# A change to a kernel

A Trainium2 kernel in raw Bass. Each change is traced through the code before it is run; then its result is given, and at the end why.

## The inputs

From the reference program:

~~~python
D_MODEL = 2048
BATCH = 1
SEQ = 256
DEPTH = 1
MLA_HEADS = 8
MLA_Q_RANK = 512
MLA_KV_RANK = 256
MLA_NOPE_DIM = 128
MLA_ROPE_DIM = 64
MLA_QK_DIM = MLA_NOPE_DIM + MLA_ROPE_DIM
MLA_V_DIM = 128
MLA_WIDTH = MLA_HEADS * MLA_V_DIM
ROPE_THETA = 10000.0
Q_BLOCK = 128
NEG_INF = -1e30
GLA_HEADS = 4
GLA_VALUE_DIM = D_MODEL // 2
GLA_KEY_DIM = GLA_VALUE_DIM // 2
GLA_HEAD_K = GLA_KEY_DIM // GLA_HEADS
GLA_HEAD_V = GLA_VALUE_DIM // GLA_HEADS
GLA_GATE_RANK = 16
GLA_GATE_TAU = 16.0
GLA_CHUNK = 64
MIX_WIDTH = MLA_WIDTH + GLA_VALUE_DIM
IN_SPLITS = (MLA_Q_RANK, MLA_KV_RANK, MLA_ROPE_DIM,
             GLA_KEY_DIM, GLA_KEY_DIM, GLA_VALUE_DIM, GLA_GATE_RANK, GLA_VALUE_DIM)
IN_COLS = sum(IN_SPLITS)
D_FF = -(-8 * D_MODEL // (3 * 256)) * 256
N_MOD = 6
RMS_EPS = 1e-6
N_MEM = 256
NSA_HEADS = 16
NSA_GROUPS = 4
NSA_HPG = NSA_HEADS // NSA_GROUPS
HEAD_DIM = 64
NSA_WIDTH = NSA_HEADS * HEAD_DIM
KV_WIDTH = NSA_GROUPS * HEAD_DIM
CMP_LEN = 32
CMP_STRIDE = 16
def setup_inputs(seed=0):
    out = dict(first_inputs(seed))
    for name, value in second_inputs(seed + 1).items():
        if name != "x":
            out[name + "_2"] = value
    return out
def setup_inputs(seed=0):
    import zlib
    import numpy as np
    out = dict(_drawn_inputs(seed))
    spreads = {}
    factors = {'g_pre_mix': 2.747,
     'g_post_mix': 4.431,
     'g_q': 8.0,
     'g_kv': 7.691,
     'g_gla': 15.135,
     'g_pre_ffn': 4.171,
     'g_post_ffn': 18.768,
     'rel_bias_2': 2.868,
     'ln_mix_pre_2': 4.563,
     'ln_mix_post_2': 4.875,
     'ln_x_pre_2': 5.249,
     'ln_x_post_2': 14.878,
     'ln_mem_2': 3.442,
     'ln_ffn_pre_2': 3.566,
     'ln_ffn_post_2': 17.056,
     'cmp_pe_2': 24.174,
     'pool_scale_2': 5.413}
    for name, (base, spread) in spreads.items():
        noise = np.random.default_rng([zlib.crc32(name.encode()), seed]).standard_normal(out[name].shape)
        drawn = base * np.exp(spread * noise) if base else spread * noise
        out[name] = __import__('jax').numpy.asarray(drawn.astype(out[name].dtype))
    for name, factor in factors.items():
        out[name] = (out[name] * factor).astype(out[name].dtype)
    return out
~~~

## The kernel

This version passes the check below. Parts that the changes do not touch are left out, as marked.

~~~python
from contextlib import ExitStack, contextmanager
import numpy as np
import concourse.bass as bass
from concourse import mybir
F32 = mybir.dt.float32
F32R = mybir.dt.float32r
I32 = mybir.dt.int32
U32 = mybir.dt.uint32
ACT = mybir.ActivationFunctionType
ALU = mybir.AluOpType
AX = mybir.AxisListType
P = 128
SEQ, D, RB = 256, 2048, 2
KT = D // P
EPS = 1e-6
NEG = -1e30
MH, QR, KVR, NOPE, ROPE, VD = 8, 512, 256, 128, 64, 128
QKD = NOPE + ROPE
HALF = ROPE // 2
GH, GK, GV, CH = 4, 128, 256, 64
# ... lines 21 to 29 left out
ZCH = [(Z_VG + 640, 400), (Z_QG, GKEY), (Z_KG, GKEY), (Z_VG, 320), (Z_VG + 320, 320), (0, 416), (416, 416), (Z_RG, 512), (Z_RG + 512, 512)]
ZN = len(ZCH)
NH, NG, HD = 16, 4, 64
HPG = NH // NG
KVW = NG * HD
CL, CS, CHID = 32, 16, 128
NCMP = (SEQ - CL) // CS + 1
# ... lines 37 to 52 left out
POOL_BANK = (2, 3, 6, 7)
# ... lines 54 to 56 left out
XH, XD = 4, 128
# ... lines 58 to 72 left out
C_ID, C_TRI, C_REV, C_ONE, C_FLIP, C_MASK, C_INVF = 0, 128, 256, 384, 512, 640, 1024
# ... lines 74 to 128 left out
        self.lin += linear
class Chain:
    def __init__(self, eng, sem):
        self.eng, self.sem, self.n = eng, sem, 0
    def __call__(self, ins):
# ... lines 134 to 140 stand in the diff
GAIN0 = {name: sum(m[1] for m in TURNS[:k] if m[2] == 1) for k, (name, _, _) in enumerate(TURNS)}
HI0 = {name: sum(m[1] * (2 if m[2] == 2 else 1) for m in TURNS[:k]) for k, (name, _, _) in enumerate(TURNS)}
WIDE = {name for name, n, _ in TURNS if n == 8}
LOW = {"cq", "ckv"}
GAINED = {name for name, _, kind in TURNS if kind == 1}
NORMS = ["x", "mem", "cq", "ckv", "o", "f1", "y1", "z2", "mix", "xq", "xo", "f2", "y2"]
POST = ["o", "y1", "mix", "xo", "y2"]
CHUNKS = [("xkv", 2), ("zin", ZN), ("uq", 3), ("uv", 2), ("wout", 4), ("zin2", 2 * Z2N), ("mix", 4), ("xq", 1), ("xo", 4)]
CHUNK0 = {name: sum(n for _, n in CHUNKS[:k]) for k, (name, _) in enumerate(CHUNKS)}
def turn_bank(name, b):
    if name in LOW:
        return 2 + (TURN0[name] + b) % 2
# ... lines 153 to 157 left out
def build(nc, A, out):
    ctx = ExitStack()
    with ctx:
        named = {}
        def S(name):
            if name not in named:
                named[name] = ctx.enter_context(nc.semaphore(name))
            return named[name]
# ... lines 166 to 170 left out
        def at(name, shape, offset, dt=F32):
            return nc.alloc_sbuf_tensor_at(name, shape, dt, offset=offset)
# ... lines 173 to 175 left out
        X = sb("X", [P, RB, D])
        xt0 = base[0]
        XTh = sb("XTh", [P, KT, SEQ], F32R)
        xt1 = base[0]
        XTl = sb("XTl", [P, KT, SEQ], F32R)
        xkT = sb("xkT", [P, XH, SEQ])
        xv = sb("xv", [P, RB, XH * XD])
        zb = base[0]
# ... lines 184 to 187 left out
        CON = sb("CON", [P, CONST_W])
        vT = sb("vT", [P, P])
        bT = sb("bT", [P, P])
        modA = sb("modA", [P, 4, KT])
        cT = sb("cT", [P, KT])
        nstat = sb("nstat", [P, len(NORMS), 3, RB])
        psq = sb("psq", [P, len(POST), RB, 4])
        eps = sb("eps", [P, 1])
        one = sb("one", [P, 1])
        mtmp = sb("mtmp", [P, KT])
        rooted = sb("rooted", [P, 1])
        xsq = sb("xsq", [P, RB, 4])
# ... lines 200 to 205 left out
        Z = at("Z", [P, RB, ZW], zb)
        Z2 = at("Z2", [P, RB, Z2W], zb)
        ROWB = at("ROWB", [P, RB, D], zb)
        MEM = at("MEM", [P, RB, D], xt0)
        XS = at("XS", [P, KT, SEQ], zb + 4 * 4096)
        HROW = at("HROW", [P, RB, 512], zb + 4 * 4096)
# ... lines 212 to 217 stand in the diff
        H2l = at("H2l", [P, 4, SEQ], zb + 4 * 7168, F32R)
        ACC = at("ACC", [P, D], zb + 4 * 13408)
        ACC2 = at("ACC2", [P, D], zb + 4 * 9216)
        JUNK2 = at("JUNK2", [P, D], zb + 4 * 11264)
        wgu = at("wgu", [GR + 1, GKEY], zb + 4 * 11264)
        aT = at("aT", [GR + 1, SEQ], zb + 4 * 12288)
        VROW = at("VROW", [P, P], zb + 4 * 12928)
        BROW = at("BROW", [P, P], zb + 4 * 13056)
        G = at("G", [P, D], misc)
        XN = at("XN", [P, RB, D], xt1)
        XG = at("XG", [P, KT, SEQ], xt1)
        MTh = at("MTh", [P, KT, SEQ], zb, F32R)
        MTl = at("MTl", [P, KT, SEQ], misc, F32R)
        assert xt1 - xt0 == 4 * 4096 and zb + 4 * 15360 <= misc
        PB = [ctx.enter_context(nc.psum_tensor(f"bank{b}", [P, 512], F32)) for b in range(8)]
        ident = CON[:, C_ID:C_ID + P]
# ... lines 234 to 240 left out
        V_PRE_MIX, V_PRE_FFN, V_LN_MIX, V_LN_X, V_LN_MEM, V_LN_FFN, V_C, V_GQ, V_GKV, V_PS = (
# ... lines 242 to 248 left out
        def f32(ap):
            return ap.bitcast(F32)
# ... lines 251 to 405 left out
            def ffn(gate, up, down, extra):
                def ada_row(q):
                    if extra and st.i is not None and st.praw == 16:
                        slab(W["w_ada"][:, bass.ds(st.i * 4 + q, 1), 5 * D:6 * D], (1, D), False)
                def part(w, j):
                    for s in range(4):
                        src = bass.ds(j * 512, 512) if st.i is not None else slice(j * 512, j * 512 + 512)
                        slab(W[w][:, 4 * s:4 * s + 4, src], (4, 512))
                def part_down(j):
                    for n in range(4):
                        src = bass.ds(j * 4, 4) if st.i is not None else slice(j * 4, j * 4 + 4)
                        slab(W[down][:, src, 512 * n:512 * n + 512], (4, 512))
                        if n % 2:
                            ada_row(2 + n // 2)
                part(gate, 0)
                part(up, 0)
                if extra:
                    bias_row(5)
                    sp.wait_ge(S("weighed"), 4 * RB)
                    load("post_in", G[:, :], A["g_post_ffn"].partition_broadcast(P))
                for first, last, per in ((0, FN_ADA, 16), (FN_ADA, FN - 2, 12)) if extra else ((0, FN - 2, 12),):
                    with sp.Fori(first, last) as i, st.loop(i, last - first, per, 12, first):
                        part(gate, i + 1)
                        ada_row(0)
                        part(up, i + 1)
                        ada_row(1)
                        part_down(i)
                part(gate, FN - 1)
                part(up, FN - 1)
                part_down(FN - 2)
                part_down(FN - 1)
# ... lines 437 to 497 left out
        def _(act):
            st = Slabs()
            def f(out_, in_, func, name, **kw):
                act.activation(out_, in_, func, **kw).then_inc(S(name), 1)
            def hi(width=2048):
                act.wait_ge(landed[st.raw % 4], st.landed())
                if st.lin >= 2:
                    act.wait_ge(slab_used, st.lins(-1))
                act.activation(wh[:, st.lin % 2, 0:width], raw[:, st.raw % 4, 0:width], ACT.Copy).then_inc(hi_made, 1)
                st.next()
# ... lines 508 to 539 left out
            def turn_hi(name, dst, k0=0, gain=None, between=None, groups=None):
                for b in groups or range(TURN_N[name]):
                    g = TURN0[name] + b
                    if between and b in (4, 6):
                        between()
                    if gain is not None:
                        act.wait_ge(S("turned"), g + 1)
                        for k in range(2):
                            kt = 2 * b + k
                            f(dst[:, k0 + kt, :], PB[turn_bank(name, b)][:, SEQ * k:SEQ * k + SEQ], ACT.Copy, "turn_hi",
                              scale=gain[:, kt:kt + 1])
                        continue
                    if name in GAINED:
                        act.wait_ge(S("gained"), GAIN0[name] + b + 1)
                        src = TMP[:, g % 2, :] if name != "x" else XS[:, 2 * b:2 * b + 2, :].rearrange("p t n -> p (t n)")
                    else:
                        act.wait_ge(S("turned"), g + 1)
                        src = PB[turn_bank(name, b)][:, :]
                    f(dst[:, k0 + 2 * b:k0 + 2 * b + 2, :].rearrange("p t n -> p (t n)"), src, ACT.Copy, "turn_hi")
                if between:
                    between()
# ... lines 561 to 710 left out
            for c in range(2):
                act.wait_ge(S("v_made"), c + 1) if c == 0 else act.wait_ge(slab_used, st.lins())
                for r in range(RB):
                    act.activation(vrow[:, r, 512 * c:512 * c + 512], PB[2 * ((CHUNK0["uv"] + c) % 2) + r][:, :],
                                   ACT.Copy).then_inc(chunk_out, 1)
            act.wait_ge(S("kr_turned"), 1)
            f(krT[:, :], PB[4][0:ROPE, 0:SEQ], ACT.Copy, "kr_out")
            for h in range(MH + 2):
# ... lines 719 to 725 left out
                if 0 <= g < MH:
                    act.wait_ge(S("maxed"), RB * (g + 1))
                    for r in range(RB):
                        part = prob[:, g % 2, P * r:P * (2 * r + 1)]
# ... lines 730 to 752 left out
            def chunk_left(name):
                act.wait_ge(S("weighed"), 4 * RB * (POST.index(name) + 1))
                act.activation(rooted[:, :], eps[:, :], ACT.Copy).then_inc(chunk_out, RB)
            turn_hi("o", XTh, between=ada_hi)
# ... lines 757 to 760 left out
                    if c and s == 0:
                        chunk_squared("o", "wout", c - 1, st.lin - 2)
            root_table()
            last_squared("o", "wout", st.lin - 1)
            post_root("o")
# ... lines 766 to 787 stand in the diff
                b0 = RB * FN * k
                def chunk(j):
                    for _ in range(0 if isinstance(j, int) and j == 0 else 3):
                        hi()
                    skip(st.praw == 16)
                    hi()
                    hi()
# ... lines 795 to 797 left out
                    for r in range(RB):
                        act.activation(SIL[:, r, :], PB[r][:, :], ACT.Silu,
                                       scale=nstat[:, NORMS.index(pre), 2, r:r + 1] if k else 1.0).then_inc(S("silu_out"), 1)
# ... lines 801 to 804 left out
                def hidden_hi(j, ht):
                    for b in range(2):
                        act.wait_ge(S("h_turned"), j * 2 + (b0 + b + 1))
                        act.activation(ht[:, 2 * b:2 * b + 2, :].rearrange("p t n -> p (t n)"), PB[4 + b][:, :],
                                       ACT.Copy).then_inc(S("hid_hi"), 1)
# ... lines 810 to 833 left out
            width = Z2_PARTS[0][1]
# ... lines 835 to 838 left out
            for c in range(4):
                for s in range(4):
# ... lines 841 to 844 left out
                    if (c, s) == (1, 0):
                        act.wait_ge(S("rooted_inv"), NORMS.index("z2") + 1)
# ... lines 847 to 850 left out
            first = st.lin - 2
            def z2_evac(n):
                part, k = n // Z2N, n % Z2N
                c0, width = Z2_PARTS[part]
                for r in range(RB):
                    act.wait_ge(S("first_row"), n - 3) if r == 0 else act.wait_ge(slab_used, first + 4 * (n - 3))
                    act.activation(Z2[:, r, c0 + width * k:c0 + width * k + width], PB[r][:, 0:width], ACT.Copy,
                                   scale=z2_scale(r)).then_inc(chunk_out, 1)
# ... lines 859 to 863 left out
            def probs(u):
                nk = P * (unit(u)[3] + 1)
                act.wait_ge(S("n_maxed"), u + 1)
                for b in range(2):
                    f(NSPROB(u % 4)[:, b * nk:b * nk + nk], NSPROB(u % 4)[:, b * nk:b * nk + nk], ACT.Exp, "n_exped",
                      bias=nst[:, u % 8, 0, b:b + 1], accum_out=nst[:, u % 8, 1, b + 1:b + 2])
# ... lines 870 to 966 left out
            act.wait_ge(S("rooted_inv"), NORMS.index("xq") + 1)
# ... lines 968 to 970 left out
            for b in range(2):
                act.wait_ge(S("xq_turned"), b + 1)
                f(xqT[:, 2 * b:2 * b + 2, :].rearrange("p h n -> p (h n)"), PB[6 + b][:, :], ACT.Copy, "xq_out",
                  scale=XD ** -0.5)
            for h in range(XH + 1):
                if h < XH:
                    act.wait_ge(S("x_maxed"), h + 1)
                    for r in range(RB):
                        if h >= 2:
                            act.wait_ge(S("xp_turned"), h - 1)
                        f(xp[:, h % 2, SEQ * r:SEQ * r + SEQ], PB[h % 2][:, SEQ * r:SEQ * r + SEQ], ACT.Exp, "x_exped",
                          bias=mst[:, h % 4, 0, r:r + 1], accum_out=mst[:, h % 4, 1, r:r + 1])
# ... lines 983 to 999 left out
        def _(pe):
            st = Slabs()
            def turn(name, src, ready, groups=None, after=None):
                ready()
                for b in groups or range(TURN_N[name]):
                    g = TURN0[name] + b
                    if name == "y":
                        pe.wait_ge(S("merged"), 3 * RB * (3 if b < 6 else 4))
                        pe.wait_ge(S("turn_free"), TURN0[name] + (b - 1 if b in (4, 5) else 0))
                    elif name in WIDE:
                        pe.wait_ge(S("turn_free"), TURN0[name] + max(0, b - 3))
                    elif g >= 2:
                        pe.wait_ge(S("turn_free"), g - 1)
                    if after and b == 0:
                        for r in range(RB):
                            pe.wait_ge(S("x_added"), added(after, 0, r + 1))
                            for d in range(2):
                                for k in range(2):
                                    mm = pe.transpose(PB[turn_bank(name, d)][:, SEQ * k + P * r:SEQ * k + P * r + P],
                                                      src(r, 2 * d + k), ident)
                                if r:
                                    mm.then_inc(S("turned"), 1)
                    if after and b < 2:
# ... lines 1023 to 1030 stand in the diff
                        for r in range(RB):
                            mm = pe.transpose(PB[turn_bank(name, b)][:, SEQ * k + P * r:SEQ * k + P * r + P],
                                              src(r, 2 * b + k), ident)
                    mm.then_inc(S("turned"), 1)
            def turn_into(name, src, ready, first_slab, after=None):
                turn(name, src, ready, range(4), after)
                for s in range(4):
                    pe.wait_ge(S("turn_free"), TURN0[name] + 2 * s + 2)
                    if s < 2 and not after:
                        turn(name, src, lambda: None, range(4 + 2 * s, 6 + 2 * s), after)
                    first_slab(s)
                    if s < 2 and after:
# ... lines 1043 to 1049 stand in the diff
                w = [t[:, st.lin % 2, 0:n * width].rearrange("p (t n) -> p t n", t=n) for t in (wh, wl)]
# ... lines 1051 to 1056 stand in the diff
                        pe.matmul(out_, hi_t[:, k, rows], w[0][:, q, :], start=first and q == 0, stop=False)
                        pe.matmul(out_, hi_t[:, k, rows], w[1][:, q, :], start=False, stop=False)
                        mm = pe.matmul(out_, lo_t[:, k, rows], w[0][:, q, :], start=False, stop=last and q == n - 1)
                    if row_done and r == 0:
                        mm.then_inc(S(row_done), 1)
                mm.then_inc(slab_used, 1)
                st.next()
            def chunk(c, kts, width, skip=(0, 0, 0, 0), free=None, turning=None, ready=None, ends=False):
                if free is not None:
# ... lines 1066 to 1069 left out
                def part(s):
                    if ready:
                        ready(s)
                    slab_mm((2 * (c % 2), 2 * (c % 2) + 1), kts[4 * s:4 * s + 4], width, s == 0, s == n - 1,
                            row_done="last_row" if ends and s == n - 1 else None)
# ... lines 1075 to 1081 left out
            ALL = list(range(KT))
            def mod_sum(v):
                pe.wait_ge(slab_done, st.raws())
                pe.wait_ge(S("mod_ready"), v + 5)
# ... lines 1086 to 1098 left out
            pe.transpose(PB[0][:, 0:126], VROW[0:126, :], ident[0:126, 0:126]).then_inc(S("vec_turned"), 1)
            pe.transpose(PB[1][:, 0:96], BROW[0:96, :], ident[0:96, 0:96]).then_inc(S("vec_turned"), 1)
            pe.wait_ge(S("rel_bias_in"), 32)
            pe.transpose(PB[2][0:BUCKETS, 0:NH], rb16[:, :], ident[0:NH, 0:NH]).then_inc(S("rel_turned"), 1)
            pe.wait_ge(S("rel_turned_out"), 1)
            pe.matmul(PB[3][0:NH, 0:SEQ], rbT[:, :], onehot[:, :], start=True, stop=True).then_inc(S("rel_made"), 1)
            turn("mem", lambda r, k: MEM[:, r, P * k:P * k + P], lambda: pe.wait_ge(S("mem_in"), 16))
            turned_ready("mem")
            turn("x", lambda r, k: XN[:, r, P * k:P * k + P], lambda: pe.wait_ge(S("normed"), RB))
# ... lines 1108 to 1225 left out
            for n in range(ZR):
# ... lines 1227 to 1254 left out
                if n == 22:
                    pe.wait_ge(chunk_out, RB * (CHUNK0["zin"] + 8))
                    turn("cq", lambda r, k: Z[:, r, Z_CQ + P * k:Z_CQ + P * k + P], lambda: pe.wait_ge(S("normed"), RB * 2))
            turn("ckv", lambda r, k: Z[:, r, Z_CKV + P * k:Z_CKV + P * k + P], lambda: pe.wait_ge(S("normed"), RB * 3))
# ... lines 1259 to 1265 left out
            for b in range(4):
                for k in range(2):
                    h = 2 * b + k
                    o = PB[4 + b][:, SEQ * k:SEQ * k + SEQ]
                    for t in range(2):
                        cols = slice(NOPE * h, NOPE * h + NOPE)
# ... lines 1272 to 1279 left out
            for c in range(2):
                n = CHUNK0["uv"] + c
                pe.wait_ge(chunk_out, RB * (n - 1))
                for r in range(RB):
                    o, rows = PB[2 * (n % 2) + r][:, :], slice(P * r, P * r + P)
                    for t in range(2):
                        cols = slice(512 * c, 512 * c + 512)
# ... lines 1287 to 1339 left out
            for _ in range(KT - ADA_FIRST - 3):
                st.next(False)
            pe.wait_ge(S("masked"), MH)
            mod_sum(3)
            for c in range(4):
                chunk(CHUNK0["wout"] + c, ALL, 512, skip=(1, 1, 1, 1), turning=None if c else (
                    "o", lambda r, k: Z[:, r, Z_QG + P * k:Z_QG + P * k + P], lambda: pe.wait_ge(S("mla_o"), RB * MH)), ends=c == 3)
                if c == 0:
                    pe.wait_ge(S("mod_ready"), 9)
# ... lines 1349 to 1364 stand in the diff
                        pe.wait_ge(S("y_added"), j * 8 + (y0 - 8 + (4, 8)[half]))
                    for s in range(4):
                        slab_mm((2 * half, 2 * half + 1), ALL[4 * s:4 * s + 4], 512, s == 0, s == 3)
                    if st.praw == 16:
                        st.next(False)
                def hidden_turn(j):
# ... lines 1371 to 1379 left out
                def down(j, ht=(HTh, HTl)):
                    pe.wait_ge(S("hid_lo"), j * 2 + (b0 + 2))
                    for n in range(4):
                        banks = ((6, 7), (0, 1), (6, 7), (2, 3))[n]
# ... lines 1384 to 1393 left out
                        slab_mm(banks, [0, 1, 2, 3], 512, True, True, lhs=ht,
                                row_done="last_row" if ht[0] is H2h and n == 3 else None)
# ... lines 1396 to 1399 left out
                for first, last, per in ((0, FN_ADA, 16), (FN_ADA, FN - 2, 12)) if k == 0 else ((0, FN - 2, 12),):
# ... lines 1401 to 1405 left out
                    if per == 16:
                        pe.wait_ge(S("y_added"), y0 + 8 + 8 * (last - 1) + 6)
# ... lines 1408 to 1415 left out
            pe.wait_ge(S("mod_ready"), 10)
# ... lines 1417 to 1420 left out
            def z2_slab(m):
# ... lines 1422 to 1425 left out
                slab_mm((0, 1), ALL[4 * s:4 * s + 4], Z2_PARTS[n // Z2N][1], s == 0, s == 3, row_done="first_row" if s == 3 else None,
                        row_free=evacuated if s == 0 and n > 4 else None)
# ... lines 1428 to 1656 left out
        def _(dve):
            st = Slabs()
            link = Chain(dve, S("dve_step"))
            def tt(out_, a, b, op):
                return dve.tensor_tensor(out_, a, b, op)
            def lo(width=2048):
                dve.wait_ge(hi_made, st.lins(1))
                tt(wl[:, st.lin % 2, 0:width], raw[:, st.raw % 4, 0:width], f32(wh[:, st.lin % 2, 0:width]),
                   ALU.subtract).then_inc(slab_done, 1)
                st.next()
# ... lines 1667 to 1679 left out
            def mod_fin(v):
                dve.wait_ge(S("mod_sum"), v + 6)
                if v == 3:
                    tt(modA[:, 2, :], PB[7][:, 0:KT], bT[:, KT * v:KT * v + KT], ALU.add)\
                        .then_inc(S("mod_ready"), 1)
                else:
                    gain = vT[:, V_PRE_FFN:V_PRE_FFN + KT]
                    link(tt(mtmp[:, :], PB[7][:, 0:KT], bT[:, KT * v:KT * v + KT], ALU.add))
                    dve.scalar_tensor_tensor(modA[:, 3, :], mtmp[:, :], 1.0, gain, ALU.add, ALU.mult)\
                        .then_inc(S("mod_ready"), 1)
# ... lines 1690 to 1701 left out
            def turn_lo(name, hi_t, lo_t, gain=None, shift=None, k0=0, between=None, groups=None):
                n = TURN_N[name]
                def gained(b):
                    g = TURN0[name] + b
                    dve.wait_ge(S("turned"), g + 1)
                    if b >= 2:
                        dve.wait_ge(S("turn_free"), g - 1)
                    for k in range(2):
                        kt = 2 * b + k
                        half = slice(SEQ * k, SEQ * k + SEQ)
                        ins = dve.tensor_scalar(TMP[:, g % 2, half], PB[turn_bank(name, b)][:, half], gain[:, kt:kt + 1],
                                                shift[:, kt:kt + 1], ALU.mult, ALU.add)
                    ins.then_inc(S("gained"), 1)
                def rest(b):
                    g = TURN0[name] + b
                    dve.wait_ge(S("turn_hi"), HI0[name] + b + 1)
                    src = TMP[:, g % 2, :] if shift is not None else PB[turn_bank(name, b)][:, :]
                    sl = (slice(None), slice(k0 + 2 * b, k0 + 2 * b + 2), slice(None))
                    tt(lo_t[sl].rearrange("p t n -> p (t n)"), src, f32(hi_t[sl].rearrange("p t n -> p (t n)")),
                       ALU.subtract).then_inc(S("turn_free"), 1)
                def gained_rest(b):
                    g = TURN0[name] + b
                    dve.wait_ge(S("turn_hi"), HI0[name] + 2 * b + 2)
                    for k in range(2):
                        kt = 2 * b + k
                        ins = dve.scalar_tensor_tensor(lo_t[:, k0 + kt, :], PB[turn_bank(name, b)][:, SEQ * k:SEQ * k + SEQ],
                                                       gain[:, kt:kt + 1], f32(hi_t[:, k0 + kt, :]), ALU.mult, ALU.subtract)
                    ins.then_inc(S("turn_free"), 1)
                if shift is not None:
                    for b in range(n + 1):
                        if b < n:
                            gained(b)
                        if b:
                            rest(b - 1)
                        if between and b in (4, 6, 8):
                            between()
                else:
                    for b in groups or range(n):
                        rest(b) if gain is None else gained_rest(b)
                        if between and b in (3, 5, 7):
                            between()
# ... lines 1743 to 1747 left out
                dve.tensor_scalar(dst[:, 1, :], X[:, 1, :], nstat[:, j, 2, 1:2], None, ALU.mult).then_inc(S("normed"), 1)
# ... lines 1749 to 1761 left out
                dve.tensor_reduce(nstat[:, j, 0, :], psq[:, q, :, :], AX.X, ALU.add).then_inc(S("squared"), RB)
# ... lines 1763 to 1780 left out
                dve.scalar_tensor_tensor(x, y, nstat[:, j, 2, r:r + 1], x, ALU.mult, ALU.add).then_inc(S("x_added"), 1)
# ... lines 1782 to 1973 left out
            def roped(part):
                for r in range(RB):
# ... lines 1976 to 1984 left out
                    tt(x1, t[0], t[1], ALU.subtract).then_inc(S("roped_half"), 1)
                    tt(x2, t[2], t[3], ALU.add).then_inc(S("roped"), 1)
                    dve.wait_ge(S("roped"), RB * (1 - part) + r + 1)
# ... lines 1988 to 1993 left out
            for t in range(MH + 3):
                h = t - 1
                if 0 <= h < MH:
# ... lines 1997 to 1999 left out
                    tt(prob[:, h % 2, :], PB[6 + h % 2][:, 0:3 * P], mask3, ALU.add).then_inc(S("masked"), 1)
# ... lines 2001 to 2027 left out
                    if c and s == 2:
                        weigh("o", c - 1)
            weigh_last("o", "wout", 0)
            post_inv("o", lambda: weigh_last("o", "wout", 1))
            dve.wait_ge(S("weighed"), 4 * RB)
# ... lines 2033 to 2062 stand in the diff
                y_name = ("y1", "y2")[k]
                for n in range(4):
                    for r in range(RB):
                        dve.memset(ROWB[:, r, 512 * n:512 * n + 512], 0.0).then_inc(S("y_added"), 1)
                b0 = RB * FN * k
                y0 = 8 * (FN + 1) * k
                def hidden(j):
                    for r in range(RB):
# ... lines 2071 to 2073 left out
                        if k == 0:
                            ins = tt(HROW[:, r, :], SIL[:, r, :], PB[2 + r][:, :], ALU.mult)
                        else:
                            ins = dve.scalar_tensor_tensor(HROW[:, r, :], PB[2 + r][:, :],
                                                           nstat[:, NORMS.index(pre), 2, r:r + 1], SIL[:, r, :], ALU.mult, ALU.mult)
                        ins.then_inc(S("h_made"), 1)
                def hidden_lo(j, ht=(HTh, HTl)):
                    for b in range(2):
                        dve.wait_ge(S("hid_hi"), j * 2 + (b0 + b + 1))
                        h, l = (t[:, 2 * b:2 * b + 2, :].rearrange("p t n -> p (t n)") for t in ht)
                        tt(l, PB[4 + b][:, :], f32(h), ALU.subtract).then_inc(S("hid_lo"), 1)
                def add(n, j, used, ends=False):
# ... lines 2086 to 2088 left out
                    banks = ((6, 7), (0, 1), (6, 7), (2, 3))[n]
                    for r in range(RB):
# ... lines 2091 to 2093 left out
                        tt(y, y, PB[banks[r]][:, :], ALU.add).then_inc(S("y_added"), 1)
# ... lines 2095 to 2142 left out
                add(2, FN - 2, st.lins(-2))
                add(3, FN - 2, st.lins(-1))
                for n in range(4):
                    if n < 3 or more:
                        lo()
                    last = st.lins(-1) if n < 3 or more else st.lins()
                    if n == 1 and k:
                        dve.wait_ge(S("gain_in"), 48)
                    if 0 < n < 3:
                        weigh(y_name, n - 1)
# ... lines 2153 to 2160 stand in the diff
                    if c or s == 3:
                        lo(4 * Z2_PARTS[0][1])
                    if (c, s) == (1, 0):
                        norm_inv("z2")
            def step_lo(m):
                if m < STEPS:
# ... lines 2167 to 2169 left out
            def raw_add(b):
# ... lines 2171 to 2174 left out
                for a in range(2):
                    rows, g = slice(HD * a, HD * a + HD), 2 * (b % 2) + a
                    for half in range(2):
                        m = n - half
                        ins = tt(tokens(rawT[k][HD * half:HD * half + HD, g, 0:CS * m]), tokens(PB[4 + b][rows, CS * half:SEQ]),
                                 peT[rows, a ^ half, k:k + 1, :].broadcast_to([HD, m, CS]), ALU.add)
                ins.then_inc(S("raw_out"), 1)
            def biased(u):
# ... lines 2183 to 2189 left out
                tt(s3, PB[2 + u % 2][:, 0:2 * nk].rearrange("p (c n) -> p c n", c=2),
                   REL[:, h:h + 1, off:off + nk].broadcast_to([P, 2, nk]), ALU.add).then_inc(S("n_added"), 1)
# ... lines 2192 to 2200 left out
            def cmp_shifted():
# ... lines 2202 to 2204 left out
                for r in range(RB):
                    n = (NCMP0, NCMP)[r]
                    c0 = (P - 1 + CL, CL - 1)[r]
                    part, top = pcs[:, r, :, 0:n], cst[:, 0, r, :]
# ... lines 2209 to 2215 left out
                    tt(part, part, top.unsqueeze(2).broadcast_to([P, NH, n]), ALU.subtract).then_inc(S("c_shifted"), 1)
# ... lines 2217 to 2223 left out
            def cmp_weighed():
                dve.wait_ge(S("gates_out"), RB)
                dve.wait_ge(S("c_exped"), RB)
                for r in range(RB):
                    part, den, wt = pcs[:, r, :, 0:(NCMP0, NCMP)[r]], cst[:, 1, r, :], cst[:, 2, r, :]
# ... lines 2229 to 2232 left out
                    tt(part, part, wt.unsqueeze(2).broadcast_to([P, NH, (NCMP0, NCMP)[r]]), ALU.mult).then_inc(S("c_prob"), 1)
# ... lines 2234 to 2248 left out
            def pool_lo(g):
                dve.wait_ge(S("pool_hi"), g + 1)
                sl = (slice(None), slice(2 * g, 2 * g + 2), slice(None))
# ... lines 2252 to 2287 left out
            def pool_scaled(g):
# ... lines 2289 to 2291 left out
                for q in range(2):
                    k = V_PS + 2 * g + q
                    ins = dve.tensor_scalar(TMPP(g)[:, SEQ * q:SEQ * q + SEQ], PB[POOL_BANK[g]][:, SEQ * q:SEQ * q + SEQ],
                                            vT[:, k:k + 1], None, ALU.mult)
                ins.then_inc(S("pool_scaled"), 1)
            def scaled_lo(g):
                dve.wait_ge(S("pool_hi"), PG + g + 1)
                sl = (slice(None), slice(2 * g, 2 * g + 2), slice(None))
                tt(XTl[sl].rearrange("p t n -> p (t n)"), TMPP(g), f32(XTh[sl].rearrange("p t n -> p (t n)")),
                   ALU.subtract).then_inc(S("pool_lo"), 1)
# ... lines 2302 to 2311 left out
            def merge(c):
                dve.wait_ge(slab_used, before + 4 * (c + 1))
                dve.wait_ge(S("merge_gated"), RB if c < 2 else 2 * RB)
                cols = slice(512 * c, 512 * c + 512)
                for r in range(RB):
                    ga, gp = (Z2[:, r, Z2_M + D * k + 512 * c:Z2_M + D * k + 512 * c + 512] for k in range(2))
                    tt(ga, ga, PB[4 * (c % 2) + r][:, :], ALU.mult).then_inc(S("merged"), 1)
                    tt(gp, gp, PB[4 * (c % 2) + 2 + r][:, :], ALU.mult).then_inc(S("merged"), 1)
                    dve.wait_ge(S("merged"), 6 * c + 3 * r + 2)
                    tt(Z2[:, r, cols], ga, gp, ALU.add).then_inc(S("merged"), 1)
# ... lines 2322 to 2347 left out
            for t in range(XH + 2):
# ... lines 2349 to 2356 left out
                if 0 <= h < XH:
                    dve.wait_ge(S("x_pv"), h + 1)
                    link(dve.reciprocal(mst[:, h % 4, 2, :], mst[:, h % 4, 1, :]))
                    for r in range(RB):
                        dve.tensor_scalar(SIL[:, r, XD * h:XD * h + XD], PB[2 + h % 2][:, P * r:P * r + XD],
                                          mst[:, h % 4, 2, r:r + 1], None, ALU.mult).then_inc(S("xatt_o"), 1)
            turn_lo("xo", XTh, XTl, k0=12)
            for c in range(4):
                lo()
                if c:
                    dve.wait_ge(S("gain_in"), 32)
# ... lines 2368 to 2374 stand in the diff
            add_chunk("y2", 3)
def kernel(**inputs):
    import concourse.bacc as bacc
    from concourse.bass_utils import run_bass_kernel_spmd
    nc = bacc.Bacc("TRN2", target_bir_lowering=False, num_devices=1, dynamic_dma_scratch_size=4096)
# ... lines 2380 to 2393 left out
~~~

## The check

Each version is built for the chip and then run in the instruction-level simulator with its race detector on. The run must end, and the outputs must be finite and agree with the reference within bounds. A version can fail by a data race, a semaphore race, a deadlock, NaN or inf, wrong values, a read of memory that it has not written, or a refusal by the build. The simulator fills memory that was never written with NaN and refuses most reads of bytes that still belong to an earlier tile. The race detector takes semaphore waits and drains, with what follows from them, as order. Queue order serves between TensorE's matmuls and transposes, except in the row-tile case below; on another engine it does not order a compute instruction's write after an earlier compute instruction's read, whatever the distance. It also counts as data races, when nothing orders them, two engines on one PSUM bank and 32-partition quadrant, reads included; two matmuls from different row tiles of one tiling mode into one bank and quadrant; and two Pool instructions in which different Q7 cores both read or both write the same 16 partitions, the cores being counted from each operand's start partition. A wait on an engine's compute instruction covers its earlier compute instructions. Most reads of SBUF or PSUM bytes last written under another tensor's name are refused, padding included.

## Change 1, to the kernel above

~~~diff
--- before.py
+++ after.py
@@ -134,7 +134,7 @@
         self.n += 1
         ins.then_inc(self.sem, 1)
         self.eng.wait_ge(self.sem, self.n)
-TURNS = [("mem", 8, 2), ("x", 8, 1), ("cq", 2, 2), ("ckv", 1, 2), ("o", 8, 0), ("f1", 8, 1), ("z2", 8, 2),
+TURNS = [("mem", 8, 2), ("x", 8, 1), ("cq", 2, 2), ("ckv", 1, 2), ("o", 8, 0), ("f1", 10, 0), ("z2", 8, 2),
          ("att", 4, 0), ("y", 8, 0), ("xq", 8, 2), ("xo", 2, 0), ("f2", 8, 2)]
 TURN_N = {name: n for name, n, _ in TURNS}
 TURN0 = {name: sum(m[1] for m in TURNS[:k]) for k, (name, _, _) in enumerate(TURNS)}
@@ -212,6 +212,8 @@
         SIL = at("SIL", [P, RB, 512], zb + 4 * 5120)
         JUNK = at("JUNK", [P, D], zb + 4 * 8192)
         TMP = at("TMP", [P, 2, 512], zb + 4 * 10240)
+        FTMP = at("FTMP", [P, 4, 512], zb + 4 * 4096)
+        DIAG = at("DIAG", [P, RB, P], zb + 4 * 10240)
         HTh = at("HTh", [P, 4, SEQ], zb + 4 * 11264, F32R)
         HTl = at("HTl", [P, 4, SEQ], zb + 4 * 12288, F32R)
         H2h = at("H2h", [P, 4, SEQ], zb + 4 * 6144, F32R)
@@ -766,22 +768,46 @@
             chunk_left("o")
             act.wait_ge(S("rel_row"), 2)
             act.dma_start(rel_d, relrow[:, :].unsqueeze(1).broadcast_to([NH, P, REL_W])).then_inc(S("rel_out"), 16)
+            def f1_row_hi(r, b):
+                act.wait_ge(S("gained"), TURN_N["x"] + 2 * r + b + 1)
+                rows = slice(P * r, P * r + P)
+                f(XTh[:, 2 * b:2 * b + 2, rows], FTMP[:, b, :].rearrange("p (t n) -> p t n", t=2)[:, :, rows], ACT.Copy, "turn_hi")
+            def f1_group_hi(b):
+                act.wait_ge(S("turned"), TURN0["f1"] + 3 + b)
+                if b >= 4:
+                    act.wait_ge(S("turn_free"), TURN0["f1"] + (b - 1 if b > 5 else 4))
+                for kt in (2 * b, 2 * b + 1):
+                    half = slice(SEQ * (kt % 2), SEQ * (kt % 2) + SEQ)
+                    kw = dict(scale=modA[:, 3, kt:kt + 1], bias=modA[:, 2, kt:kt + 1])
+                    act.activation(XTh[:, kt, :], PB[4 + b % 4][:, half], ACT.Identity, **kw)
+                    ins = act.activation(FTMP[:, b % 4, half], PB[4 + b % 4][:, half], ACT.Identity, **kw)
+                ins.then_inc(S("turn_hi"), 1)
             def ffn(k, pre, after, more, gain=None):
                 if k == 0:
                     j = NORMS.index(pre)
                     for r in range(RB):
-                        for c in range(4):
-                            act.wait_ge(S("x_added"), 4 * r + c + 1)
-                            if c + r:
-                                act.wait_ge(S("x_sq"), 4 * r + c)
-                            f(JUNK2[:, 512 * c:512 * c + 512], X[:, r, 512 * c:512 * c + 512], ACT.Square, "x_sq",
+                        for c in range(2):
+                            act.wait_ge(S("x_added"), 4 * r + 2 * c + 2)
+                            if r:
+                                act.wait_ge(S("x_sq"), c + 1)
+                            f(JUNK2[:, 1024 * c:1024 * c + 1024], X[:, r, 1024 * c:1024 * c + 1024], ACT.Square, "x_sq",
                               accum_out=xsq[:, r, c:c + 1])
-                            if (r, c) in ((1, 0), (1, 3)):
-                                act.wait_ge(S("squared"), RB * j + r + (c == 3))
-                                part = slice(0, 1) if c == 0 else slice(1, 2)
-                                f(nstat[:, j, 1, part], nstat[:, j, 0, part], ACT.Sqrt, "row_rooted" if c == 0 else "rooted",
-                                  scale=1.0 / D, bias=eps[:, 0:1])
-                turn_hi(pre, XTh, gain=gain, between=hi)
+                        if r:
+                            f1_row_hi(0, 0)
+                        act.wait_ge(S("squared"), RB * j + r + 1)
+                        f(nstat[:, j, 1, r:r + 1], nstat[:, j, 0, r:r + 1], ACT.Sqrt, "row_rooted", scale=1.0 / D,
+                          bias=eps[:, 0:1])
+                    f1_row_hi(0, 1)
+                    hi()
+                    f1_row_hi(1, 0)
+                    f1_row_hi(1, 1)
+                    act.wait_ge(S("mod_ready"), 10)
+                    for b in range(2, 8):
+                        f1_group_hi(b)
+                        if b in (3, 5):
+                            hi()
+                else:
+                    turn_hi(pre, XTh, gain=gain, between=hi)
                 if k:
                     norm_stats(pre, lambda r: X[:, r, :], D, after)
                     act.wait_ge(S("rooted_inv"), NORMS.index(pre) + 1)
@@ -1023,8 +1049,6 @@
                         continue
                     if after:
                         pe.wait_ge(S("x_added"), added(after, b // 2))
-                    if name == "f1":
-                        pe.wait_ge(S("normed"), RB * 3 + 1 + b // 2 + 1)
                     if name == "o" and b == 3:
                         pe.wait_ge(S("mod_ready"), 9)
                     for k in range(2):
@@ -1043,7 +1067,7 @@
                         turn(name, src, lambda: None, range(4 + 2 * s, 6 + 2 * s), after)
             def turned_ready(name):
                 pe.wait_ge(S("turn_free"), TURN0[name] + TURN_N[name])
-            def slab_mm(banks, kts, width, first, last, lhs=None, row_done=None, row_free=None):
+            def slab_mm(banks, kts, width, first, last, lhs=None, row_done=None, row_free=None, row_ready=None):
                 hi_t, lo_t = lhs or (XTh, XTl)
                 pe.wait_ge(slab_done, st.raws(1))
                 n = len(kts)
@@ -1051,6 +1075,8 @@
                 for r in range(RB):
                     if row_free is not None:
                         pe.wait_ge(chunk_out, row_free + r + 1)
+                    if row_ready is not None:
+                        row_ready(r)
                     for q, k in enumerate(kts):
                         rows = slice(P * r, P * r + P)
                         out_ = PB[banks[r]][:, 0:width]
@@ -1349,16 +1375,46 @@
                     gain_rows((4, 5, 6, 7))
             pe.wait_ge(S("g_out"), 4)
             mod_sum(4)
+            def f1_turn(b, rows=range(RB)):
+                for k in range(2):
+                    for r in rows:
+                        mm = pe.matmul(PB[4 + b % 4][:, SEQ * k + P * r:SEQ * k + P * r + P],
+                                       X[:, r, P * (2 * b + k):P * (2 * b + k) + P], DIAG[:, r, :], start=True, stop=True)
+                if b < 2 or 1 in rows:
+                    mm.then_inc(S("turned"), 1)
+            def f1_rows(r):
+                if r:
+                    f1_turn(2, (1,))
+                    f1_turn(3, (1,))
+                pe.wait_ge(S("turn_free"), TURN0["f1"] + 2 * r + 2)
             def ffn(k, pre):
                 b0 = RB * FN * k
                 y0 = 8 * (FN + 1) * k
                 def gate_up(j, half):
                     if isinstance(j, int) and j == 0:
                         if half == 0:
-                            rows = X if k else ROWB
-                            turn_into(pre, lambda r, q: rows[:, r, P * q:P * q + P],
-                                      lambda: None,
-                                      lambda s: slab_mm((0, 1), ALL[4 * s:4 * s + 4], 512, s == 0, s == 3), "xo" if k else None)
+                            first_slab = lambda s: slab_mm((0, 1), ALL[4 * s:4 * s + 4], 512, s == 0, s == 3,
+                                                           row_ready=f1_rows if k == 0 and s == 0 else None)
+                            if k:
+                                turn_into(pre, lambda r, q: X[:, r, P * q:P * q + P], lambda: None, first_slab, "xo")
+                                return
+                            pe.wait_ge(S("normed"), RB * 3 + 1)
+                            for b in range(4):
+                                f1_turn(b, (0,))
+                            pe.wait_ge(S("normed"), RB * 3 + 2)
+                            f1_turn(0, (1,))
+                            f1_turn(1, (1,))
+                            first_slab(0)
+                            f1_turn(4)
+                            f1_turn(5)
+                            pe.wait_ge(S("turn_free"), TURN0["f1"] + 6)
+                            first_slab(1)
+                            f1_turn(6)
+                            f1_turn(7)
+                            pe.wait_ge(S("turn_free"), TURN0["f1"] + 8)
+                            first_slab(2)
+                            pe.wait_ge(S("turn_free"), TURN0["f1"] + 10)
+                            first_slab(3)
                             return
                     else:
                         pe.wait_ge(S(("silu_out", "h_made")[half]), j * RB + b0)
@@ -2033,30 +2089,55 @@
             j, n = NORMS.index("o"), NORMS.index("f1")
             for c in range(4):
                 x_add(j, 0, c)
+            def row_squared(r):
+                dve.wait_ge(S("x_sq"), 2 * r + 2)
+                dve.tensor_reduce(nstat[:, n, 0, r:r + 1], xsq[:, r, 0:2], AX.X, ALU.add).then_inc(S("squared"), 1)
+            def row_diag(r):
+                dve.wait_ge(S("row_rooted"), r + 1)
+                link(dve.reciprocal(nstat[:, n, 2, r:r + 1], nstat[:, n, 1, r:r + 1]))
+                dve.tensor_scalar(DIAG[:, r, :], ident, nstat[:, n, 2, r:r + 1], None, ALU.mult).then_inc(S("normed"), 1)
+            def f1_row_made(r, b):
+                dve.wait_ge(S("turned"), TURN0["f1"] + 2 * r + b + 1)
+                for k in range(2):
+                    kt = 2 * b + k
+                    part = slice(SEQ * k + P * r, SEQ * k + P * r + P)
+                    ins = dve.tensor_scalar(FTMP[:, b, part], PB[4 + b][:, part], modA[:, 3, kt:kt + 1], modA[:, 2, kt:kt + 1],
+                                            ALU.mult, ALU.add)
+                ins.then_inc(S("gained"), 1)
+            def f1_row_lo(r, b):
+                dve.wait_ge(S("turn_hi"), HI0["f1"] + 2 * r + b + 1)
+                rows = slice(P * r, P * r + P)
+                tt(XTl[:, 2 * b:2 * b + 2, rows], FTMP[:, b, :].rearrange("p (t n) -> p t n", t=2)[:, :, rows],
+                   f32(XTh[:, 2 * b:2 * b + 2, rows]), ALU.subtract).then_inc(S("turn_free"), 1)
+            def f1_group_lo(b):
+                dve.wait_ge(S("turn_hi"), HI0["f1"] + 3 + b)
+                sl = (slice(None), slice(2 * b, 2 * b + 2), slice(None))
+                tt(XTl[sl].rearrange("p t n -> p (t n)"), FTMP[:, b % 4, :], f32(XTh[sl].rearrange("p t n -> p (t n)")),
+                   ALU.subtract).then_inc(S("turn_free"), 1)
             x_add(j, 1, 0)
-            dve.wait_ge(S("x_sq"), 4)
-            dve.tensor_reduce(nstat[:, n, 0, 0:1], xsq[:, 0, :], AX.X, ALU.add).then_inc(S("squared"), 1)
             x_add(j, 1, 1)
+            row_squared(0)
+            mod_fin(4)
             x_add(j, 1, 2)
+            row_diag(0)
             x_add(j, 1, 3)
-            dve.wait_ge(S("row_rooted"), 1)
-            dve.reciprocal(nstat[:, n, 2, 0:1], nstat[:, n, 1, 0:1]).then_inc(S("row_inv"), 1)
-            mod_fin(4)
-            dve.wait_ge(S("row_inv"), 1)
-            dve.wait_ge(S("x_added"), 4 * RB)
-            dve.tensor_scalar(ROWB[:, 0, :], X[:, 0, :], nstat[:, n, 2, 0:1], None, ALU.mult).then_inc(S("normed"), 1)
-            dve.wait_ge(S("x_sq"), 4 * RB)
-            dve.tensor_reduce(nstat[:, n, 0, 1:2], xsq[:, 1, :], AX.X, ALU.add).then_inc(S("squared"), 1)
-            dve.wait_ge(S("rooted"), n + 1)
-            dve.reciprocal(nstat[:, n, 2, 1:2], nstat[:, n, 1, 1:2]).then_inc(S("rooted_inv"), 1)
-            dve.wait_ge(S("rooted_inv"), n + 1)
-            for c in range(4):
-                cols = slice(512 * c, 512 * c + 512)
-                dve.tensor_scalar(ROWB[:, 1, cols], X[:, 1, cols], nstat[:, n, 2, 1:2], None, ALU.mult).then_inc(S("normed"), 1)
-            def ffn(k, pre, gain, shift, more):
-                if k == 0:
-                    turn_lo(pre, XTh, XTl, gain=gain, shift=shift, between=lo)
-                else:
+            dve.wait_ge(S("mod_ready"), 10)
+            f1_row_made(0, 0)
+            f1_row_made(0, 1)
+            row_squared(1)
+            f1_row_lo(0, 0)
+            row_diag(1)
+            f1_row_lo(0, 1)
+            f1_row_made(1, 0)
+            f1_row_made(1, 1)
+            f1_row_lo(1, 0)
+            f1_row_lo(1, 1)
+            for b in range(2, 8):
+                if b in (2, 4, 6):
+                    lo()
+                f1_group_lo(b)
+            def ffn(k, pre, gain, more):
+                if k:
                     added_turn_lo("xo", pre, gain, lo)
                     norm_inv(pre)
                     dve.wait_ge(S("rooted_inv"), NORMS.index(pre) + 1)
@@ -2153,8 +2234,7 @@
                     add(n, FN - 1, last, n == 3)
                 weigh(y_name, 2, (0,))
                 post_inv(y_name, lambda: weigh(y_name, 2, (1,)))
-            dve.wait_ge(S("mod_ready"), 10)
-            ffn(0, "f1", modA[:, 3, :], modA[:, 2, :], True)
+            ffn(0, "f1", None, True)
             added_turn_lo("y1", "z2", vT[:, V_LN_MIX:V_LN_MIX + KT], lambda: lo(4 * Z2_PARTS[0][1]), lambda: weigh("y1", 3))
             for c in range(4):
                 for s in range(4):
@@ -2368,7 +2448,7 @@
                     weigh("xo", c - 1)
             weigh_last("xo", "xo", 0)
             post_inv("xo", lambda: weigh_last("xo", "xo", 1))
-            ffn(1, "f2", vT[:, V_LN_FFN:V_LN_FFN + KT], None, False)
+            ffn(1, "f2", vT[:, V_LN_FFN:V_LN_FFN + KT], False)
             for c in range(3):
                 add_chunk("y2", c)
             weigh("y2", 3)
~~~

### Trace

1. The hunks in order.
 - TURNS: f1 goes from ("f1", 8, 1) to ("f1", 10, 0), so it leaves WIDE and GAINED.
 - New buffers: FTMP (words 4096 to 6144 from zb) and DIAG (10240 to 10496).
 - ACT: f1_row_hi and f1_group_hi; squares in two halves per row; both Sqrts now increment `row_rooted`; `turn_hi` only for k = 1.
 - PE turn: the f1 `normed` wait is removed.
 - PE slab_mm: `row_ready` is added.
 - PE ffn: f1_turn multiplies X by DIAG into banks 4 to 7, by row for b < 4.
 - DVE: row_squared, row_diag, f1_row_made, f1_row_lo and f1_group_lo replace the ROWB scaling. The `row_inv`, `rooted` and `rooted_inv` lines for f1 go.
 - DVE ffn: the `shift` argument is dropped, and both calls are adapted.

2. Do the f1 counts match ten? `turned`: b = 0, 1 with row 0 give 2, with row 1 give 2, b = 2, 3 with row 1 give 2, b = 4..7 give 4, so 10. Row 0 of b = 2, 3 gives none, by `if b < 2 or 1 in rows`. `turn_hi` and `turn_free`: 4 by rows plus 6 groups, so 10 each. HI0 uses kind 0, so 10. TURN0["z2"] rises by 2 to 37, and parity is kept. `gained`: x gives 8, f1 gives 4, and ACT waits for 8 + 2r + b + 1, which is 9 to 12. The counts agree.

3. Can PE write a bank that is being read? f1_turn(0, (1,)) writes bank 4, which f1_row_made(0, 0) reads on DVE. PE first waits for `normed` RB*3 + 2, set in row_diag(1), after both f1_row_made(0, *) on DVE; a wait covers earlier instructions. f1_turn(4) reuses bank 4 after `turn_free` +4, behind f1_row_lo(1, 1). f1_turn(6) reuses bank 6 after +6, behind group 3, whose DVE work waited for ACT's read. Bank 7 holds the mod 4 sum: mod_fin(4) precedes row_diag(0), and PE waits for `normed` +1 before f1_turn(3, (0,)). Closed.

4. FTMP slots. ACT writes slot b % 4. Groups 4 and 5 wait for `turn_free` +4, so all row subtractions are done, and these followed ACT's own reads through `turn_hi`. Group 6 waits for +5, the reader of slot 2; group 7 waits for +6, the reader of slot 3. SIL and HROW lie over FTMP, but their inputs come from slabs that PE finishes after `turn_free` +10. Closed on printed lines.

5. Is DIAG legal and written? `DIAG[:, r, :]` is the identity times `nstat[:, n, 2, r:r+1]`, and `link` waits for the reciprocal. X.T @ DIAG gives the scaled transpose, in fp32, with start and stop set. ACC2 (9216 to 11264) covers DIAG; its users are left out, and row_diag(0) stands after mod_fin(4), which waits for PE's sum. Nothing printed shows an overlap in time.

6. Does the f1 prologue itself finish? ACT's row 0 squares need `x_added` 2 and 4. `squared` is 10 before f1; row_squared(0) makes 11, and Sqrt on row 0 waits for RB*5 + 1 = 11. `row_rooted` 1 frees row_diag(0), PE turns, and DVE makes `gained` 9. Row 1's squares need `x_added` 8, given before row_diag(1). ACT then does f1_row_hi(0, 0), and row_squared(1) brings `squared` to 12. DVE's f1_row_lo(0, 0) has its `turn_hi`, then `row_rooted` 2 frees row_diag(1). ACT calls `hi()` three times and DVE `lo()` three times, as before. The third `hi()` needs slab 1 used, which needs `turn_free` +6 and DVE's first `lo()`; both come earlier. No cycle here.

7. What did the removed increments feed? Old ACT incremented `rooted` once for f1 (the c == 3 case), and old DVE had `dve.wait_ge(S("rooted"), n + 1)`, then `.then_inc(S("rooted_inv"), 1)` and `dve.wait_ge(S("rooted_inv"), n + 1)`. With NORMS = x, mem, cq, ckv, o, f1, y1, z2, ..., n = 5. The old self-wait for 6 protected the reciprocal just issued, so `rooted_inv` stood at exactly 5 before f1, one per norm. In the new code both f1 Sqrts increment `row_rooted`, and the reciprocals go through `link`, which increments `dve_step`. Neither `rooted` nor `rooted_inv` gets an f1 increment.

8. Are later waits lowered? NORMS still contains f1, and the waits still go by index: ACT has `act.wait_ge(S("rooted_inv"), NORMS.index("z2") + 1)`, which is 8. Old count: 5, f1 gives 6, y1 gives 7, z2 gives 8. New count: 5, y1 gives 6, z2 gives 7. The printed norm_inv("z2") stands at (c, s) = (1, 0) on DVE, where ACT waits too. ACT at 7 of 8 cannot go on to evacuate z2.

9. Could a later norm supply the missing one? The next is mix, whose inputs depend on z2 chunks that ACT evacuates after this wait. DVE's continued `lo()` calls also need `hi_made` from ACT. So no increment can arrive. The bodies of post_inv and norm_inv are left out; if they wait for `rooted` by index as the old f1 code did, the stop comes already at y1, where 7 is wanted and 6 is reached. ffn 1 has the same form: `dve.wait_ge(S("rooted_inv"), NORMS.index(pre) + 1)`.

10. Weighing. The banks, FTMP slots and f1 counts close. The missing increments of `rooted` and `rooted_inv` hold on every schedule, with unchanged index-based waits after them. The forecast is a hang after the first feed-forward block, at the y1 or z2 norm.

Verdict before the run: it deadlocks (chance of passing: 4 in 100).

### Result

The version deadlocked.

~~~text
DeadlockException: Deadlock detected!
simulate(): machine quiescent with 30 timeline(s) still parked — deadlock:
  core 0 I-12757: parked on SemWait { wait: SyncWait { sync_type: semaphore, id: 138, ant_name: Some("rooted"), wait_mode: sem_ge_imm, wait_value: Some(7), wait_reg: None }, receive_overhead_ns: 7 }
  core 0 I-14204: parked on SemWait { wait: SyncWait { sync_type: semaphore, id: 96, ant_name: Some("barrier_Pool_Activation_PE_DVE_SP_gather"), wait_mode: sem_ge_imm, wait_value: Some(4), wait_reg: None }, receive_overhead_ns: 8 }
  core 0 I-2069: parked on SemWait { wait: SyncWait { sync_type: semaphore, id: 130, ant_name: Some("turned"), wait_mode: sem_ge_imm, wait_value: Some(38), wait_reg: None }, receive_overhead_ns: 8 }
[cut]
~~~

## Trying a fix

Steps 7 to 9 found this fault. The message shows `rooted` (wait 7): with n = 5 before f1 and none from f1, y1 reaches 6, likely in post_inv. `turned` 38 is z2's first group, behind that stop. Row 1 must again feed `rooted` and `rooted_inv`.

~~~diff
--- before.py
+++ after.py
@@ -796,5 +796,5 @@
                             f1_row_hi(0, 0)
                         act.wait_ge(S("squared"), RB * j + r + 1)
-                        f(nstat[:, j, 1, r:r + 1], nstat[:, j, 0, r:r + 1], ACT.Sqrt, "row_rooted", scale=1.0 / D,
+                        f(nstat[:, j, 1, r:r + 1], nstat[:, j, 0, r:r + 1], ACT.Sqrt, "rooted" if r else "row_rooted", scale=1.0 / D,
                           bias=eps[:, 0:1])
                     f1_row_hi(0, 1)
@@ -2094,6 +2094,11 @@
                 dve.tensor_reduce(nstat[:, n, 0, r:r + 1], xsq[:, r, 0:2], AX.X, ALU.add).then_inc(S("squared"), 1)
             def row_diag(r):
-                dve.wait_ge(S("row_rooted"), r + 1)
-                link(dve.reciprocal(nstat[:, n, 2, r:r + 1], nstat[:, n, 1, r:r + 1]))
+                dve.wait_ge(S("rooted" if r else "row_rooted"), n + 1 if r else 1)
+                inv = dve.reciprocal(nstat[:, n, 2, r:r + 1], nstat[:, n, 1, r:r + 1])
+                if r:
+                    inv.then_inc(S("rooted_inv"), 1)
+                    dve.wait_ge(S("rooted_inv"), n + 1)
+                else:
+                    link(inv)
                 dve.tensor_scalar(DIAG[:, r, :], ident, nstat[:, n, 2, r:r + 1], None, ALU.mult).then_inc(S("normed"), 1)
             def f1_row_made(r, b):
~~~

Row 1's Sqrt brings `rooted` to 6 and its reciprocal brings `rooted_inv` to 6, so y1 finds 7 and the later index waits count as before. Row 0 keeps `row_rooted` and `link`, and each reciprocal is still awaited before DIAG reads it. The `turned`, `turn_hi`, `turn_free` and `lo()` counts agree. What stays open is a race or wrong values behind the hang, mainly where DIAG and FTMP lie over buffers with left-out users. Chance of passing: 83 in 100.

The patched version passed the check.

The pass confirms that both restored counts suffice together; no run tested either hunk alone, and the patched version was not run on a chip. It cures the fault: the increments exist again, no check is loosened, and of the change only row 1's move to `row_rooted` and `link` is taken back. "Row 1 must again feed" is too strong: one increment per semaphore from either row would restore the count. Placing the stop in post_inv guessed at a left-out body.

## Why change 1 failed

The rule comes from the code: `rooted` and `rooted_inv` count one increment per norm, and later waits go by `NORMS.index`. Before the change, f1's row 1 Sqrt on ACT and its DVE reciprocal gave one increment each, which kept count and index together.

A chip would hang as well, since no instruction in the failing version supplies the missing increment; not run.

The trace in hindsight. The trace's forecast was right. Step 7 decided it by finding both lost increments.

Step 8's "y1 gives 6, z2 gives 7" counts as if y1 were passed: the stop likely precedes y1's reciprocal, which leaves `rooted_inv` at 5. Its "ACT at 7 of 8" is then false as the place of the stop: ACT likely stops in z2's `turn_hi`, before its wait for 8.

Step 9's conditional branch, "7 is wanted and 6 is reached", matches the message. It rested on the left-out body of post_inv, and step 7's "one per norm" also rested on left-out lines.

The pass of the patched version, which keeps the banks, FTMP and DIAG placement, settles the doubt in step 5 over ACC2 for the checker. The trace named no second fault, and the run showed none.

To carry over. When a rewritten stage changes the semaphore its instructions increment, list each increment removed from a shared counter. Then check every later wait on that counter whose value still includes the removed increments, whether it is written as a number or computed from a list index.
